# A change to a kernel

A Trainium2 kernel in raw Bass. Each change is traced through the code before it is run; then its result is given, and at the end why.

## The inputs

From the reference program:

~~~python
D_MODEL = 1024
BATCH = 1
SEQ = 256
DEPTH = 1
N_MOD = 6
EPS = 1e-6
GM_CHUNK = 128
GM_HEAD = 128
GM_GROUPS = D_MODEL // GM_HEAD
GM_WIDTH = GM_GROUPS * GM_HEAD
SSM_INNER = 2 * D_MODEL
SSM_HEAD_DIM = 64
SSM_HEADS = SSM_INNER // SSM_HEAD_DIM
SSM_GROUPS = 8
SSM_STATE = 128
SSM_CONV = 4
SSM_CHUNK = 128
CONV_DIM = SSM_INNER + 2 * SSM_GROUPS * SSM_STATE
D_FF = 4 * D_MODEL
IN_SIZES = (GM_WIDTH, GM_WIDTH, SSM_INNER, CONV_DIM, SSM_HEADS, D_MODEL, D_MODEL)
IN_WIDTH = sum(IN_SIZES)
DEPTH_2 = 2
N_MIXERS = 3
D_FF_2 = 2816
LN_EPS = 1e-5
DEEPNORM_ALPHA = (2 * DEPTH_2) ** 0.25
DEEPNORM_BETA = (8 * DEPTH_2) ** -0.25
A_HEADS = 8
A_HEAD_DIM = D_MODEL // A_HEADS
MOBA_BLOCK = 256
MOBA_TOPK = 3
MOBA_Q_CHUNK = 32
REL_BUCKETS = 32
REL_MAX_EXACT = REL_BUCKETS // 2
REL_MAX_DIST = 128
POOL_WINDOWS = (2, 4, 8, 16)
POOL_GROUP = D_MODEL // len(POOL_WINDOWS)
C_HEADS = 4
C_HEAD_DIM = D_MODEL // C_HEADS
C_CONV = 4
C_CHUNK = 64
_drawn_inputs = setup_inputs
def setup_inputs(seed=0):
    out = dict(first_inputs(seed))
    for name, value in second_inputs(seed + 1).items():
        if name != "x":
            out[name + "_2"] = value
    return out
def setup_inputs(seed=0):
    import zlib
    import numpy as np
    out = dict(_drawn_inputs(seed))
    spreads = {}
    factors = {'b_mod': 3.4,
     'gm_norm_w': 22.004,
     'gm_bs': 4.761,
     'conv_b': 8.0,
     'd_skip': 6.682,
     'ssm_norm_w': 6.571,
     'rel_bias_2': 4.799}
    for name, (base, spread) in spreads.items():
        noise = np.random.default_rng([zlib.crc32(name.encode()), seed]).standard_normal(out[name].shape)
        drawn = base * np.exp(spread * noise) if base else spread * noise
        out[name] = jnp.asarray(drawn.astype(out[name].dtype))
    for name, factor in factors.items():
        out[name] = (out[name] * factor).astype(out[name].dtype)
    return out
~~~

## The kernel

This version passes the check below. Parts that the changes do not touch are left out, as marked.

~~~python
import concourse.bass as bass
from concourse import mybir
from contextlib import ExitStack
F32 = mybir.dt.float32
F32R = mybir.dt.float32r
ACT = mybir.ActivationFunctionType
ALU = mybir.AluOpType
AX = mybir.AxisListType
P = 128
T = 256
TT = T // P
D = 1024
KD = D // P
CHUNK = 512
PANEL = 4 * CHUNK
BANKS = 4
# ... lines 17 to 63 left out
STAGES = (
# ... lines 65 to 68 left out
    ("pool_in", 8, 2, "keep"), ("pool_group", 2, 2, "scale"), ("pool_out", 8, 2, "deep"),
# ... lines 70 to 72 left out
NORMED = ("out", "ff2", "down0", "att_out", "down1", "down2", "pool_out", "down3")
SUMMED_AHEAD = tuple(n for n in NORMED if n not in ("out", "att_out", "pool_out"))
WIDE = ("ff1", "gu0", "gu1", "gu2", "gu3")
LONG = ("ff2", "down0", "down1", "down2", "down3")
COUNTED = {
    "activated": ("glu",),
    "multiplied": ("relu2", "glu"),
    "operand": ("relu2", "glu"),
}
URGENT = ("add1", "deep", "keep", "scale")
# ... lines 83 to 87 left out
def before(sem, stage):
    mixed = 4 if sem == "operand" else 0
# ... lines 90 to 97 left out
    for stage, g, p in DENSE[KD:]:
# ... lines 99 to 128 left out
def two_blocks(nc, panels, x_in, c_in, cols_in, heads_in, ws_in, bs_in, wdt_in, rel_in, onehot_in, inv_in,
               skew, cum_rows, out):
    ctx = ExitStack()
    with ctx:
# ... lines 133 to 138 left out
        XS = sb("XS", [P, KD, 2, T])
        st = sb("st", [P, 4, T])
        part = sb("part", [P, 2, T])
        ident = sb("ident", [P, P])
# ... lines 143 to 225 left out
        c_keep = sb("c_keep", [P, D], F32, inv_stack)
        inv_stack.close()
        second.close()
        banks = ctx.enter_context(nc.psum_tensor("banks", [P, 2 * BANKS, CHUNK], F32))
        def sem(name):
            return ctx.enter_context(nc.semaphore(name))
        loaded = [sem(f"panel_loaded_{r}") for r in range(RAW)]
        x_landed = [sem(f"x_landed_{b}") for b in range(4)]
        rows_landed = [sem(f"rows_landed_{r}") for r in range(ROW_SLOTS)]
        panel_hi, panel_lo, half_used = sem("panel_hi"), sem("panel_lo"), sem("half_used")
        taken, activated, multiplied = sem("banks_taken"), sem("activated"), sem("multiplied")
        operand_hi, operand_lo = sem("operand_hi"), sem("operand_lo")
        first_bank_done = sem("first_bank_done")
        half_taken = {name: sem(f"{name}_taken") for name in GROUP_ORDER}
        bank_done, bank_x = sem("bank_done"), sem("bank_x")
        act_step = sem("act_step")
        vec_step = sem("vec_step")
        S = {n: sem(n) for n in (
            "params_loaded c_loaded late_loaded consts_ready c_spread late_panel c_kept c_silu c_rowed c_moved scales_raised "
            "v_folded x_folded x_log rel_hi rel_split v_log mod_used mod_taken ws_loaded dt_got silu_done mix_sum "
            "norm_whole norm_squares stat_log mean_sum x_early squares stat_sums stat_var stat_root stat_mean norm_part norm_centred norm_y norm_hi norm_lo norm_x "
            "ident_r_ready "
            "sgu_vn sgu_vt sgu_vcopy sgu_mix sgu_y sgu_hi sgu_lo ws_masked "
# ... lines 249 to 255 stand in the diff
        block = ctx.enter_context(nc.Block())
        xb = XS[:, :, 0, :]
        sq = XS[:, :, 1, :]
        c_late = xbc[:, 16:20, :].rearrange("p b t -> p (b t)")
        causal = part[:, :, :].rearrange("p a t -> p (a t)")[:, 0:3 * P]
        ev8 = ev[:, :, :, :].rearrange("p a b t -> p (a b) t")
        def decay(n):
            flat = ev[:, :, :, :].rearrange("p a b t -> p (a b t)")
            return flat[:, n % 2 * 6 * P:(n % 2 + 1) * 6 * P]
        def output_bank(n):
            return 5 + 2 * (n % 2)
        def xdt(g, t):
            return XS[:, 4 + 2 * (g % 2) + t, 1, :]
        def stat_bank(stage):
            if stage in ("x", "v"):
                return {"x": 4, "v": 7}[stage]
            return BANKS * ((FIRST_GROUP[INDEX[stage] + 1] - 1) % 2)
        att_group = FIRST_GROUP[INDEX["att_out"]] % 2
        NEAR, FAR = BANKS * att_group, BANKS * (1 - att_group)
        def value_bank(g, t):
            return (NEAR, FAR + 2)[g] + t
        def score_bank(h):
            return FAR + h % 2
        def head_bank(h):
            return NEAR + (2 if h == HEADS - 1 else 3)
        def att_half(i):
            return FIRST_PANEL[INDEX["vals"]] + i // 2, i % 2
# ... lines 283 to 288 stand in the diff
            if not (isinstance(value, int) and value <= 0):
                eng.wait_ge(s, value)
        def groups(eng, s, body):
            n = STAGES[s][2]
            if n >= 4:
                with eng.Fori(0, n // 2) as turn:
                    body(2 * turn, 0, turn)
                    body(2 * turn + 1, 1, turn)
                if n % 2:
                    body(n - 1, 0, None)
            else:
                for g in range(n):
                    body(g, g % 2, None)
        def by_bank(s, g):
            return STAGES[s][0] in NORMED and isinstance(g, int) and g == STAGES[s][2] - 1
        def bank_count(s, b):
            return (BANKS - 1) * NORMED.index(STAGES[s][0]) + b + 1
        def split_slot(s, u, p):
            return (FIRST_PANEL[s] + 2 * u + p) % SPLIT
        def raw_turn(q):
            return (q + MODS) // RAW
        def ahead(s, g, u, turn, p):
            q = FIRST_PANEL[s] + 2 * g + p + SPLIT
            place = FIRST_PANEL[s] + 2 * u + p + SPLIT
# ... lines 313 to 324 left out
        def run(eng, s, split, take_up):
            kb, n, kind = STAGES[s][1:4]
            if kb == 8:
                def body(g, u, turn):
                    split(*ahead(s, g, u, turn, 0))
                    last = kind in URGENT and isinstance(g, int) and g == n - 1
                    if last and STAGES[s][0] in NORMED:
                        take_up(s, g, (FIRST_GROUP[s] + u) % 2)
                    elif last:
# ... lines 334 to 341 left out
            for q in range(FIRST_PANEL[s], FIRST_PANEL[s + 1]):
                a = q + SPLIT
                last = q == FIRST_PANEL[s + 1] - 1
                alone = last and STAGES[s][0] in NORMED
# ... lines 346 to 352 left out
        def split_after(split, stage_name, half):
            q = FIRST_PANEL[INDEX[stage_name] + 1] - 1 + SPLIT
# ... lines 355 to 357 left out
        def _(sp):
            sp.dma_start(c_one[:, :], c_in).then_inc(S["c_loaded"], 16)
            sp.dma_start(rel[0:32, :], rel_in).then_inc(S["rel_loaded"], 16)
            sp.dma_start(onehot[:, :], onehot_in).then_inc(S["rel_loaded"], 16)
            for b in range(0, KD, 2):
                sp.dma_start(xb[:, b:b + 2, :], x_in[:, b:b + 2, :]).then_inc(x_landed[b // 2], 16)
# ... lines 364 to 383 left out
            for g in range(4):
                sp.wait_ge(S["norm_x"], KD * 5 + 2 * (g + 1))
                two = slice(2 * g, 2 * g + 2)
                sp.dma_start(out[:, two, :], xb[:, two, :]).then_inc(S["x_stored"], 16)
            sp.wait_ge(S["x_stored"], 64)
        @block.gpsimd
        def _(pool):
            pool.memset(ident[:, :], 0.0).then_inc(S["consts_ready"], 1)
# ... lines 392 to 396 left out
            pool.affine_select(out=ident[:, :], in_=ident[:, :], compare_op=ALU.not_equal, fill=1.0,
# ... lines 398 to 401 left out
            pool.memset(rel[32:33, :], MASKED).then_inc(S["rel_masked"], 1)
# ... lines 403 to 405 left out
            pool.wait_ge(S["rev_copied"], 7)
            pool.wait_ge(S["rev_other"], 1)
            pool.dma_start(skew.rearrange("q (h t) -> q h t", t=BIAS_COLS), rev[:, :, :]).then_inc(S["rev_stored"], 16)
# ... lines 409 to 425 left out
            def gating(m):
                pool.wait_ge(S["y_skip"], m + 1)
                pool.tensor_tensor(xbc[:, m, :], xbc[:, m, :], z_t[:, m, :], ALU.mult).then_inc(S["y_gated"], 1)
# ... lines 429 to 431 left out
                pool.tensor_tensor(sq[:, m % 4, :], xbc[:, m, :], xbc[:, m, :], ALU.mult).then_inc(S["y_sq"], 1)
# ... lines 433 to 478 left out
            for h in range(HEADS):
                pool.dma_start(near[:, h, :], skewed[:, h * BIAS_COLS:h * BIAS_COLS + T]).then_inc(S["near_loaded"], 16)
            def add_first_group(n):
                k = n - 2
                done = BANKS * SUMMED_AHEAD.index(NORMED[k])
                pool.wait_ge(taken, FIRST_GROUP[INDEX[NORMED[k]]] + 1)
# ... lines 485 to 502 left out
            for i in range(6):
                if NORMED[i + 2] in SUMMED_AHEAD:
                    add_first_group(4 + i)
                if NORMED[i + 2] == "down2":
# ... lines 507 to 511 left out
                for m in range(KD if i < 5 else 0):
                    at = COLS["ln_b"] + KD * i + m
                    pool.tensor_scalar(xb[:, m, :], xb[:, m, :], cols[:, at:at + 1], None, ALU.add)\
                        .then_inc(S["norm_x"], 1)
        @block.tensor
        def _(pe):
            def products(group_u, q, panel_slot, operand, k, starts, stops, chunks=range(4), ready=None, rounded=None, each=None,
                         blocks=range(BANKS), wide=False):
                def wide_product(b, c):
                    bank, at, kk = banks[:, BANKS * group_u + b, :], c * CHUNK + b * P, k + c - chunks[0]
                    pe.matmul(bank, w_hi[:, panel_slot, at:at + P], operand[:, kk, :, :].rearrange("p a t -> p (a t)"),
                              start=starts and c == chunks[0], stop=False)
                    return pe.matmul(bank[:, 0:T], w_lo[:, panel_slot, at:at + P], operand[:, kk, 0, :], start=False,
                                     stop=stops and c == chunks[-1])
                def product(b, c):
# ... lines 527 to 533 left out
                    pe.matmul(acc, w_lo[:, panel_slot, at:at + P], operand[:, kk, 0, :],
                              start=starts and c == chunks[0], stop=False)
                    pe.matmul(acc, w_hi[:, panel_slot, at:at + P], operand[:, kk, 1, :], start=False, stop=False)
                    return pe.matmul(acc, w_hi[:, panel_slot, at:at + P], operand[:, kk, 0, :],
                                     start=False, stop=stops and c == chunks[-1])
                def whole_block(c):
# ... lines 540 to 543 left out
                    for acc, at in accs:
                        pe.matmul(acc, w_lo[:, panel_slot, at:at + P], operand[:, kk, 0, :],
                                  start=starts and c == chunks[0], stop=False)
                        pe.matmul(acc, w_hi[:, panel_slot, at:at + P], operand[:, kk, 0, :], start=False, stop=False)
                    ready(kk + 1)
                    for rest, (acc, at) in zip(rests, accs):
                        last = pe.matmul(rest, w_hi[:, panel_slot, at:at + P], operand[:, kk, 1, :], start=False,
                                         stop=stops and c == chunks[-1])
                    return last
                if each is not None:
                    pe.wait_ge(panel_lo, 2 * q + 1)
                    for b in blocks:
                        for c in range(4):
# ... lines 557 to 561 left out
                            elif c == 3:
# ... lines 563 to 581 left out
            def stage_k8(name, operand, ready=None, rounded=None):
                s = INDEX[name]
                def body(g, u, turn):
                    for p in range(2):
# ... lines 586 to 588 left out
                        if name == "pool_in" and g == 1 and p == 1:
                            products((FIRST_GROUP[s] + u) % 2, FIRST_PANEL[s] + 3, split_slot(s, u, p), operand, 4, False, True,
                                     each=S["pool_block"], blocks=POOL_BLOCKS)
                            continue
                        products((FIRST_GROUP[s] + u) % 2, FIRST_PANEL[s] + 2 * g + p, split_slot(s, u, p), operand, 4 * p,
# ... lines 594 to 609 left out
            def operand_of(name, blocks):
                return lambda k: pe.wait_ge(operand_lo, before("operand", INDEX[name]) + -(-k // blocks))
            def stage_long(name, operand, kb, ready):
                s = INDEX[name]
                for q in range(panels_of(STAGES[s])):
# ... lines 615 to 617 left out
                    for g, chunks in parts.items():
# ... lines 619 to 623 left out
                        products((FIRST_GROUP[s] + g) % 2, FIRST_PANEL[s] + q, (FIRST_PANEL[s] + q) % SPLIT, operand, k,
                                 k == 0, k + len(chunks) == kb, chunks=chunks,
                                 each=bank_done if k + len(chunks) == kb and by_bank(s, g) else None, wide=g == 0)
            def plan_half(q, half, operand, ready=None):
# ... lines 628 to 630 left out
                for h, bank in enumerate(PLAN_BANKS[stage, g]):
# ... lines 632 to 634 left out
                    for b in (2 * h, 2 * h + 1):
                        acc = banks[:, bank, b % 2 * T:b % 2 * T + T]
                        for c in (2 * half, 2 * half + 1):
# ... lines 638 to 641 left out
                            pe.matmul(acc, w_lo[:, q % SPLIT, at:at + P], operand[:, k, 0, :],
                                      start=p == 0 and c == 0 and b % 2 == 0, stop=False)
                            pe.matmul(acc, w_hi[:, q % SPLIT, at:at + P], operand[:, k, 1, :], start=False, stop=False)
                            last = pe.matmul(acc, w_hi[:, q % SPLIT, at:at + P], operand[:, k, 0, :], start=False,
# ... lines 646 to 649 left out
            def front_half(k, half):
                pe.wait_ge(panel_lo, 2 * k + half + 1)
                pe.wait_ge(S["norm_lo"], k + 1)
                if k == 0:
                    pe.wait_ge(S["rev_copied"], 7 if half else 2)
# ... lines 655 to 662 left out
            def stats(n, mean, stage=None):
                b = stat_bank(stage)
                if stage in NORMED:
                    k = NORMED.index(stage)
                    mean_at, square_at = banks[:, b, 0:T], banks[:, b + 1, 0:T]
# ... lines 668 to 672 left out
                    if mean:
                        if not late:
                            whole(mean_at, 0, True)
                        pe.matmul(mean_at, mean_w[:, :], xb[:, KD - 2, :], start=late, stop=False)
                        pe.wait_ge(taken, FIRST_GROUP[INDEX[stage] + 1])
                        last = pe.matmul(mean_at, mean_w[:, :], xb[:, KD - 1, :], start=False, stop=not late)
                        if not late:
                            last.then_inc(S["mean_sum"], 1)
                    if not late:
                        pe.wait_ge(S["norm_squares"], k + 1 - (k > NORMED.index("att_out")))
                        whole(square_at, 1, True)
                    if late:
                        pe.wait_ge(S["squares"], KD * n + KD - 1)
                        pe.matmul(square_at, mean_w[:, :], sq[:, KD - 2, :], start=True, stop=False)
                        whole(mean_at, 0, False).then_inc(S["mean_sum"], 1)
# ... lines 688 to 701 left out
            def busy_border(stage):
                k, bank = NORMED.index(stage) + 1, stat_bank(stage) + 3
# ... lines 704 to 710 left out
            def bias_rows(first, n):
                for h in range(first, first + n):
                    if h == 4:
                        pe.wait_ge(S["c_rowed"], 1)
                    if h in (5, 7):
                        pe.wait_ge(S["rev_copied"], h - 4)
                    if h == 6:
                        pe.wait_ge(S["rev_other"], 1)
                    to = banks[:, REV_BANK[h], :]
                    pe.matmul(to, rel_r[:, 0, h:h + 1].to_broadcast([33, P]), onehot_r[:, :], start=True, stop=False)
                    pe.matmul(to, rel_r[:, 1, h:h + 1].to_broadcast([33, P]), onehot_r[:, :], start=False, stop=True)\
                        .then_inc(S["rev_done"], 1)
# ... lines 723 to 752 left out
            def v_turned(j):
# ... lines 754 to 756 left out
                for m in (2 * j, 2 * j + 1):
                    for t in range(TT):
                        last = pe.transpose(banks[:, 5 + j % 3, (m % 2 * TT + t) * P:(m % 2 * TT + t + 1) * P],
                                            v_t[:, m, t * P:t * P + P], ident[:, :])
# ... lines 761 to 814 left out
            def scores_and_tokens(g):
# ... lines 816 to 822 left out
                for t in range(TT):
                    for m in range(2):
                        last = pe.transpose(banks[:, 4, (2 * t + m) * P:(2 * t + m + 1) * P],
                                            xbc[:, 2 * g + m, t * P:t * P + P], ident[:, :])
# ... lines 827 to 926 left out
            def att_transpose(h):
# ... lines 928 to 930 left out
                for n in range(3):
                    last = pe.transpose(banks[:, NEAR + 2, n * P:n * P + P], probs[:, h % 4, n * P:n * P + P], ident[:, :])
# ... lines 933 to 966 left out
                pe.wait_ge(taken, FIRST_GROUP[s] - 1 + n)
                pe.wait_ge(S["pool_lo"], n + 1)
                for b in POOL_BLOCKS if n else range(BANKS):
                    m = BANKS * (1 - n) + b
                    if n and b == 0:
                        pe.wait_ge(S["pool_lo"], 3)
                    for k in range(2):
                        at = (2 * n + b // 2) * CHUNK + k * T + (b % 2) * P
                        pair = PG[:, m // 2 * 2 + k, :, :]
                        acc = banks[:, pool_bank(n, b), 0:T]
                        pe.matmul(acc, w_lo[:, POOLED % SPLIT, at:at + P], pair[:, 0, :], start=k == 0, stop=False)
                        pe.matmul(acc, w_hi[:, POOLED % SPLIT, at:at + P], pair[:, 1, :], start=False, stop=False)
                        last = pe.matmul(acc, w_hi[:, POOLED % SPLIT, at:at + P], pair[:, 0, :],
                                         start=False, stop=k == 1)
                last.then_inc(half_used, 1)
            def pool_ready(k):
                n, b = (k - 1) // BANKS, (k - 1) % BANKS
                if b == BANKS - 1:
                    pe.wait_ge(taken, FIRST_GROUP[s] + n + 1)
                else:
                    pe.wait_ge(S["pool_y_lo"], (BANKS - 1) * n + b + 1)
            stage_k8("pool_out", H, pool_ready)
            stats(norm[0], True, "pool_out")
# ... lines 990 to 995 stand in the diff
                for half in halves:
                    if half == 0:
                        act.wait_ge(loaded[r], 16 * turn + 16)
                    need(act, half_used, 2 * (q - SPLIT if behind is None else behind) + half + 1)
                    w = slice(half * PANEL // 2, (half + 1) * PANEL // 2)
                    act.activation(w_hi[:, sl, w], raw[:, r, w], ACT.Copy).then_inc(panel_hi, 1)
            def square(s, g, b):
                if b < BANKS - 1:
                    act.wait_ge(bank_x, bank_count(s, b))
                else:
                    act.wait_ge(taken, FIRST_GROUP[s] + g + 1)
                act.activation(sq[:, BANKS * g + b, :], xb[:, BANKS * g + b, :], ACT.Square).then_inc(S["squares"], 1)
            def group_banks(G):
                return banks[:, BANKS * G:BANKS * G + BANKS, 0:T]
            def products_done(s, g):
                act.wait_ge(half_used, 2 * through(s, g))
            def stage(name, post):
                run(act, INDEX[name], split, post)
            def nothing(s, g, G):
                pass
            def keep_rest(s, g, G, to):
                products_done(s, g)
                act.activation(to, banks[:, BANKS * G:BANKS * G + BANKS, T:2 * T], ACT.Copy).then_inc(S["rest_kept"], 1)
            def round_into(dest, blocks=BANKS):
                view = dest[:, :, 0, :].rearrange("p (g b) t -> p g b t", b=blocks)
                def post(s, g, G):
                    act.wait_ge(multiplied, before("multiplied", s) + g + 1)
                    act.activation(view[:, g, :, :], ev[:, G, 0:blocks, :], ACT.Copy).then_inc(operand_hi, 1)
                return post
            def glu_post(s, g, G):
                need(act, operand_lo, before("operand", s) + g - 1)
# ... lines 1027 to 1029 left out
                round_into(HH, 2)(s, g, G)
            def relu2_post(s, g, G):
                need(act, operand_lo, before("operand", s) + g - 1)
                keep_rest(s, g, G, ev[:, G, :, :])
                round_into(HH)(s, g, G)
            def squares_post(s, g, G):
                if by_bank(s, g):
                    act.preload_act_table_set("natural_log_exp_and_others")
                    for b in range(BANKS):
                        if b == BANKS - 1 and STAGES[s][0] in SUMMED_AHEAD:
                            split_after(split, STAGES[s][0], 0)
                        square(s, g, b)
                    return
                act.wait_ge(taken, FIRST_GROUP[s] + g + 1)
                act.activation(by_group(sq)[:, g, :, :], by_group(xb)[:, g, :, :], ACT.Square)\
                    .then_inc(S["squares"], BANKS)
            act.wait_ge(S["tiny_set"], 2)
            def load_table(func):
                act.activation(tiny[:, 1:2], tiny[:, 0:1], func).then_inc(act_step, 1)
            def root(n):
                load_table(ACT.Sqrt)
                act.wait_ge(S["stat_var"], n + 1)
                act.activation(st[:, 1, :], st[:, 1, :], ACT.Sqrt).then_inc(S["stat_root"], 1)
# ... lines 1053 to 1059 stand in the diff
                    act.wait_ge(S["stat_var"], n + 1)
                    act.activation(st[:, 1, :], st[:, 1, :], ACT.Ln).then_inc(S["stat_log"], 1)
                    act.wait_ge(S["stat_log"], n - 3)
                else:
                    act.wait_ge(S["stat_sums"], n + 1)
                    act.activation(st[:, 1, :], banks[:, stat_bank(stage_name) + 1, 0:T], ACT.Ln, bias=tiny[:, 2:3])\
                        .then_inc(S["stat_var"], 1)
                    act.wait_ge(S["stat_var"], n + 1)
                act.activation(st[:, 2, :], st[:, 1, :], ACT.Exp, scale=-0.5).then_inc(S["stat_root"], 1)
            def norm_rounded(k, src, bias, stage_name):
                for m in range(KD):
                    act.wait_ge(S["norm_y"], KD * k + m + 1)
                    if bias is None:
                        ins = act.activation(H[:, m, 0, :], src[:, m, :], ACT.Copy)
                    else:
                        ins = act.activation(H[:, m, 0, :], src[:, m, :], ACT.Identity, bias=bias[:, m:m + 1])
                    ins.then_inc(S["norm_hi"], 1)
                    if m == 3:
                        split_after(split, stage_name, 1)
            def rev_copy(h):
                act.wait_ge(S["rev_done"], h + 1)
                act.activation(rev[:, h, :], banks[:, REV_BANK[h], :], ACT.Copy).then_inc(S["rev_copied"], 1)
            def x_square(b):
                act.wait_ge(x_landed[b // 2], 16)
                act.activation(sq[:, b:b + 2, :], xb[:, b:b + 2, :], ACT.Square).then_inc(S["squares"], 2)
# ... lines 1085 to 1095 left out
            act.activation(st[:, 1, :], st[:, 1, :], ACT.Ln).then_inc(S["x_log"], 1)
            act.wait_ge(S["x_log"], 1)
            act.activation(st[:, 2, :], st[:, 1, :], ACT.Exp, scale=-0.5).then_inc(S["stat_root"], 1)
# ... lines 1099 to 1117 left out
            act.activation(ident_r[:, :], ident[:, :], ACT.Copy).then_inc(S["ident_r_ready"], 1)
            act.wait_ge(S["late_loaded"], 32)
            act.activation(wdt_r[:, :, 0, :], wdt[:, :, :], ACT.Copy).then_inc(S["wdt_hi"], 1)
            def bank_ready(stage, g, h):
                if stage in ("v", "u"):
                    act.wait_ge(half_used, 2 * KD - (stage == "v"))
                elif h == 0:
# ... lines 1125 to 1127 left out
            def evict(dest, func, stage, g, h, scale=1.0):
                bank_ready(stage, g, h)
                at = BANKS * g + 2 * h
                act.activation(dest[:, at:at + 2, :].rearrange("p b t -> p (b t)"), banks[:, PLAN_BANKS[stage, g][h], :],
                               func, scale=scale).then_inc(half_taken[stage], 1)
            def v_squares(g, h):
                act.wait_ge(half_taken["v"], taken_count("v", g, h))
                at = BANKS * g + 2 * h
                act.activation(sq[:, at:at + 2, :], v_t[:, at:at + 2, :], ACT.Square).then_inc(S["squares"], 2)
            def first_taps(g, h):
# ... lines 1138 to 1140 left out
                for b in (2 * h, 2 * h + 1):
                    m = BANKS * g + b
                    w, c0 = COLS["conv_w"] + CONV * m + CONV - 1, COLS["conv_b"] + m
                    act.activation(ev[:, n % 2, b, :], banks[:, PLAN_BANKS["xbc", g][h], b % 2 * T:b % 2 * T + T],
                                   ACT.Identity, bias=cols[:, c0:c0 + 1], scale=cols[:, w:w + 1])\
# ... lines 1146 to 1150 left out
            def copy_turned(j):
                act.wait_ge(S["sgu_vt"], j + 1)
                act.activation(v_nat[:, 2 * j:2 * j + 2, :, :].rearrange("p m t d -> p (m t d)"),
                               banks[:, 5 + j % 3, :], ACT.Copy).then_inc(S["sgu_vcopy"], 1)
            def sgu_rounded(j):
                act.wait_ge(S["sgu_y"], j + 1)
                act.activation(YA[:, 2 * j:2 * j + 2, 0, :], u_t[:, 2 * j:2 * j + 2, :], ACT.Copy).then_inc(S["sgu_hi"], 1)
            def logs_and_roots():
# ... lines 1159 to 1163 left out
                act.activation(st[:, 1, :], st[:, 1, :], ACT.Ln).then_inc(S["v_log"], 1)
                act.wait_ge(S["v_log"], 1)
                act.activation(st[:, 2, :], st[:, 1, :], ACT.Exp, scale=-0.5).then_inc(S["stat_root"], 1)
# ... lines 1167 to 1169 left out
            def decay_gaps(n):
                act.wait_ge(rows_landed[n % ROW_SLOTS], 16 * (n // ROW_SLOTS) + 16)
                for r in range(2):
                    h = 2 * n + r
                    for t, (at, size) in enumerate(((0, T), (T, P))):
                        gaps = rows[:, n % ROW_SLOTS, 3 * P * r + at:3 * P * r + at + size]
                        act.activation(gaps, gaps, ACT.Relu, bias=dtv[:, 4, t, h:h + 1], scale=-1.0)\
                            .then_inc(S["decay_gaps"], 1)
            owed = None
            for q in range(KD - SPLIT, FILL):
# ... lines 1180 to 1187 left out
                if n == 15:
                    act.wait_ge(S["cum_done"], 1)
                    act.activation(cum_row[:, :], banks[0:32, 6, 0:3 * P], ACT.Copy).then_inc(S["cum_copied"], 1)
                for half in range(2):
# ... lines 1192 to 1196 left out
                    if ends and name == "z":
                        if g == 0 and half == 0:
                            act.wait_ge(S["rev_stored"], 16)
# ... lines 1200 to 1229 left out
            def decays(n):
# ... lines 1231 to 1235 left out
                act.activation(decay(n), rows[:, n % ROW_SLOTS, :], ACT.Exp, scale=-1.0).then_inc(S["exp_done"], 1)
            def y_roots(first, count):
# ... lines 1238 to 1241 left out
                act.activation(st[:, at:at + count, :], st[:, at:at + count, :], ACT.Ln).then_inc(S["y_log"], count)
                act.wait_ge(S["y_log"], first + count)
                act.activation(st[:, at:at + count, :], st[:, at:at + count, :], ACT.Exp, scale=-0.5)\
                    .then_inc(S["y_root"], count)
            def y_hi(g):
                act.wait_ge(S["y_f"], 2 * (g + 1))
                act.activation(YB[:, 2 * g:2 * g + 2, 0, :], xbc[:, 2 * g:2 * g + 2, :], ACT.Copy).then_inc(S["y_hi"], 1)
            act.wait_ge(S["sgu_lo"], 4)
            for n in range(PAIRS):
# ... lines 1251 to 1253 left out
                elif n + 1 < PAIRS:
# ... lines 1255 to 1274 left out
            for q in range(AT["branch_ssm", 0, 0], len(DENSE)):
# ... lines 1276 to 1279 left out
                for half in range(2):
                    if p == 3:
                        view = MX[:, BANKS * g + 2 * half:BANKS * g + 2 * half + 2, 0, :]
                        act.wait_ge(S["mix_sum"], 2 * g + half + 1)
                        act.activation(view, ev8[:, BANKS * g + 2 * half:BANKS * g + 2 * half + 2, :], ACT.Copy, scale=0.5)\
# ... lines 1285 to 1296 left out
            norm_rounded(2, xb, None, "ff2")
            norms = [3]
            def layer_norm(stage_name, last=False):
                border_root(norms[0] + 1, True, stage_name)
                at = COLS["ln_b"] + KD * (norms[0] - 3)
                if not last:
                    norm_rounded(norms[0], xb, cols[:, at:at + KD], stage_name)
                else:
                    for m in range(KD):
                        act.wait_ge(S["norm_y"], KD * norms[0] + m + 1)
                        act.activation(xb[:, m, :], xb[:, m, :], ACT.Identity, bias=cols[:, at + m:at + m + 1])\
# ... lines 1308 to 1323 left out
            def probs_turned(h):
# ... lines 1325 to 1327 left out
                act.activation(probs_t[:, h % 4, :], banks[:, NEAR + 2, 0:3 * P], ACT.Copy).then_inc(S["pt_copied"], 1)
            def head_rounded(h):
                act.wait_ge(S["o_done"], h + 1)
                act.activation(AO[:, h, 0, :], banks[:, head_bank(h), 0:T], ACT.Copy).then_inc(S["o_hi"], 1)
            for i in range(14):
# ... lines 1333 to 1336 left out
                if i in (3, 7):
                    for t in range(TT):
                        act.activation(v_tok[:, t, i // 4 * CHUNK:i // 4 * CHUNK + CHUNK], banks[:, value_bank(i // 4, t), :],
                                       ACT.Copy).then_inc(S["v_copied"], 1)
# ... lines 1341 to 1344 left out
            for b in range(BANKS):
# ... lines 1346 to 1349 left out
                act.activation(sq[:, b, :], xb[:, b, :], ACT.Square).then_inc(S["squares"], 1)
# ... lines 1351 to 1357 left out
            def pool_kept():
                s = INDEX["pool_in"]
                products_done(s, 0)
                act.activation(pu[:, BANKS:KD, PAD:], group_banks(FIRST_GROUP[s] % 2), ACT.Copy).then_inc(taken, 1)
            def pool_pair_kept(w):
# ... lines 1363 to 1368 left out
                act.activation(pu[:, 2 * w:2 * w + 2, PAD:], banks[:, bank:bank + 2, 0:T], ACT.Copy)\
                    .then_inc(S["pool_kept"] if w else taken, 1)
            def pool_rounded(n):
                b = (slice(BANKS, KD), slice(2, 4), slice(0, 2))[n]
                act.wait_ge(S["pool_f"], n + 1)
                act.activation(PG[:, b, 0, :], pooled[:, b, :], ACT.Copy).then_inc(S["pool_hi"], 1)
            def pool_scaled(n):
                act.wait_ge(half_used, 2 * POOLED + n + 1)
                for b in range(BANKS):
                    at = COLS["pool_scale"] + BANKS * (1 - n) + b
                    act.activation(H[:, BANKS * n + b, 0, :], banks[:, pool_bank(n, b), 0:T], ACT.Copy,
                                   scale=cols[:, at:at + 1]).then_inc(S["pool_y_hi"], 1)
# ... lines 1381 to 1400 left out
        def _(vec):
# ... lines 1402 to 1433 left out
            def both_parts(s, g, G, to):
                vec.wait_ge(S["rest_kept"], wide_before(s) + g + 1)
                vec.tensor_tensor(to, group_banks(G), to, ALU.add).then_inc(taken, 1)
            def keep_post(dest):
                def post(s, g, G):
                    products_done(s, g)
                    vec.tensor_copy(by_group(dest[:, :, :])[:, g, :, :], group_banks(G)).then_inc(taken, 1)
                return post
            def lo_into(dest, blocks=BANKS):
                view = dest.rearrange("p (g b) a t -> p g b a t", b=blocks)
                def post(s, g, G):
                    vec.wait_ge(operand_hi, before("operand", s) + g + 1)
# ... lines 1446 to 1448 left out
            def glu_post(s, g, G):
                both_parts(s, g, G, ev[:, G, :, :])
                vec.wait_ge(activated, before("activated", s) + g + 1)
                vec.scalar_tensor_tensor(ev[:, G, 0:2, :], ev[:, G, 0:2, :], 0.5, ev[:, G, 2:BANKS, :], ALU.mult, ALU.mult)\
                    .then_inc(multiplied, 1)
                lo_into(HH[:, 0:22, :, :], 2)(s, g, G)
            def relu2_post(s, g, G):
                both_parts(s, g, G, ev[:, G, :, :])
                vec.wait_ge(taken, FIRST_GROUP[s] + g + 1)
                vec.scalar_tensor_tensor(ev[:, G, :, :], ev[:, G, :, :], 0.0, ev[:, G, :, :], ALU.max, ALU.mult)\
                    .then_inc(multiplied, 1)
                lo_into(HH[:, :, :, :])(s, g, G)
            def deep_x(m, e):
                return vec.scalar_tensor_tensor(xb[:, m, :], xb[:, m, :], ALPHA, e, ALU.mult, ALU.add)
            def added_x(m, e):
                return vec.tensor_tensor(xb[:, m, :], xb[:, m, :], e, ALU.add)
            def gated_x(col):
                def new_x(m, e):
                    return vec.scalar_tensor_tensor(xb[:, m, :], e, mod[:, col + m:col + m + 1], xb[:, m, :],
                                                    ALU.mult, ALU.add)
                return new_x
            def add_block(name, m):
                k = NORMED.index(name)
# ... lines 1472 to 1479 left out
            def add_square(name):
                k = NORMED.index(name)
# ... lines 1482 to 1500 left out
            def stage_x(name, new_x, biased=0, more_x=None, own_split=None):
                def take_up(s, g, G):
                    if biased:
                        vec.wait_ge(S["norm_x"], KD * biased)
                    if by_bank(s, g):
                        last_group(name, g, G, new_x)
                        if name in SUMMED_AHEAD:
                            split_after(split, name, 0)
                        else:
                            split_half(FIRST_PANEL[s + 1], 1)
                        return
                    products_done(s, g)
                    if name in LONG:
                        for b in range(BANKS):
                            new_x(BANKS * g + b, banks[:, BANKS * G + b, 0:T]).then_inc(S["x_first"], 1)
                        for b in range(BANKS):
                            vec.wait_ge(S["x_first"], BANKS * LONG.index(name) + b + 1)
                            last = more_x(BANKS * g + b, banks[:, BANKS * G + b, T:2 * T])
                    else:
                        for b in range(BANKS):
                            last = new_x(BANKS * g + b, banks[:, BANKS * G + b, 0:T])
                    last.then_inc(taken, 1)
                    if name not in SUMMED_AHEAD:
                        for m in (1, 2, 3):
                            add_block(name, m)
                run(vec, INDEX[name], own_split or (split if name in SUMMED_AHEAD else split_but_last(name)), take_up)
            def centred(stage, m):
                vec.tensor_tensor(xb[:, m, :], xb[:, m, :], banks[:, stat_bank(stage), 0:T], ALU.subtract)\
# ... lines 1529 to 1537 stand in the diff
                    step(vec.scalar_tensor_tensor(st[:, 1, :], banks[:, b + 1, 0:T], eps, st[:, 3, :], ALU.add, ALU.subtract))
                    vec.tensor_scalar(st[:, 1, :], st[:, 1, :], eps, None, ALU.max).then_inc(S["stat_var"], 1)
                else:
                    vec.tensor_scalar(st[:, 1, :], banks[:, b, T:2 * T], eps, None, ALU.add).then_inc(S["stat_var"], 1)
            def inverse_root(n):
                vec.wait_ge(S["stat_root"], n + 1)
# ... lines 1544 to 1552 stand in the diff
                    if bias is None:
                        ins = vec.tensor_tensor(H[:, m, 1, :], dest[:, m, :], H[:, m, 0, :], ALU.subtract)
                    else:
                        ins = vec.scalar_tensor_tensor(H[:, m, 1, :], dest[:, m, :], bias[:, m:m + 1], H[:, m, 0, :],
                                                       ALU.add, ALU.subtract)
                    ins.then_inc(S["norm_lo"], 1)
                if mean:
                    centred(stage_name, 2)
                    centred(stage_name, 3)
                vec.wait_ge(S["stat_root"], k + 2)
                for m in range(KD + 1):
                    if m == 5 or m == 3 and stage_name not in SUMMED_AHEAD:
# ... lines 1565 to 1571 stand in the diff
                    if m > 1 and operand:
                        lo(m - 1)
            def mod_panel(n, between=None):
                pair = (KD + n, n) if n < KD else (2 * n, 2 * n + 1)
                if n < MODS_IN_GATES:
                    q = PLAN.index(("mod", n, 0))
                    vec.wait_ge(loaded[q % RAW], 16 * (q // RAW) + 16)
                    panel, by = raw[:, q % RAW, :], c_row[:, :]
                else:
                    vec.wait_ge(S["late_panel"], 16 * (n - MODS_IN_GATES + 1))
                    vec.wait_ge(S["c_kept"], 1)
                    panel, by = late_w[:, :], c_keep[:, :]
                for c, m in enumerate(pair):
                    weights = panel[:, c * D:c * D + D]
                    if n == 0 and c == 1:
                        between()
                    last = vec.scalar_tensor_tensor(weights, weights, 1.0, by, ALU.mult, ALU.mult,
                                                    accum_out=mod[:, m:m + 1])
                last.then_inc(S["mod_used"], 1)
                vec.wait_ge(S["mod_used"], n + 1)
                at = COLS["b_mod"]
                both = slice(n, KD + n + 1, KD) if n < KD else slice(2 * n, 2 * n + 2)
                vec.tensor_tensor(mod[:, both], mod[:, both], cols[:, at:at + 48][:, both], ALU.add).then_inc(S["mod_taken"], 1)
            def x_scaled(m):
                vec.scalar_tensor_tensor(ev8[:, m, :], xb[:, m, :], mod[:, KD + m:KD + m + 1], st[:, 2, :], ALU.mult,
                                         ALU.mult).then_inc(S["norm_y"], 1)
# ... lines 1598 to 1603 left out
            vec.wait_ge(S["rel_loaded"], 32)
            vec.wait_ge(S["rel_masked"], 1)
# ... lines 1606 to 1611 left out
            vec.wait_ge(S["rev_done"], 2)
            vec.tensor_copy(rev[:, 1, :], banks[:, REV_BANK[1], :]).then_inc(S["rev_other"], 1)
# ... lines 1614 to 1638 left out
            def dt_argument():
# ... lines 1640 to 1644 left out
                vec.scalar_tensor_tensor(scratch, y_v, -1.0, y_v, ALU.mult, ALU.min).then_inc(S["dt_y"], 1)
# ... lines 1646 to 1650 left out
            def dt_and_a():
# ... lines 1652 to 1654 left out
                vec.scalar_tensor_tensor(a_v, dt_v, -1.0, ea[:, :].unsqueeze(1).to_broadcast([P, TT, 32]),
                                         ALU.mult, ALU.mult).then_inc(S["dt_a"], 1)
            def running_sums():
                vec.wait_ge(S["cum_done"], 1)
                vec.tensor_scalar(run_sum, banks[:, 5, 0:64].rearrange("p (t h) -> p t h", t=TT), 1.0, None, ALU.mult)\
                    .then_inc(S["cum_got"], 1)
            def v_normed():
                vec.wait_ge(S["stat_root"], 2)
                for m in range(KD):
                    at = COLS["gm_norm"] + m
                    vec.scalar_tensor_tensor(v_t[:, m, :], v_t[:, m, :], cols[:, at:at + 1], st[:, 2, :], ALU.mult,
                                             ALU.mult).then_inc(S["sgu_vn"], 1)
            def sgu_gated(j):
# ... lines 1668 to 1670 left out
                vec.tensor_tensor(u_t[:, two, :], mixed, u_t[:, two, :], ALU.mult).then_inc(S["sgu_y"], 1)
# ... lines 1672 to 1675 left out
            def other_taps(g, h):
                n = GROUP_ORDER["xbc"].index(g)
                bank = PLAN_BANKS["xbc", g][h]
                for tap in range(CONV - 2, -1, -1):
# ... lines 1680 to 1684 left out
                    for b in (2 * h, 2 * h + 1):
                        w = COLS["conv_w"] + CONV * (BANKS * g + b) + tap
                        last = vec.scalar_tensor_tensor(ev[:, n % 2, b, back:T], banks[:, bank, b % 2 * T:b % 2 * T + T - back],
                                                        cols[:, w:w + 1], ev[:, n % 2, b, back:T], ALU.mult, ALU.add)
# ... lines 1689 to 1725 left out
            def decayed_scores(n):
# ... lines 1727 to 1729 left out
                vec.tensor_tensor(two, two, cb[:, n // 2 % 2, :].unsqueeze(1).to_broadcast([P, 2, 3 * P]),
                                  ALU.mult).then_inc(S["m_done"], 1)
            def causal_scores(g):
# ... lines 1733 to 1735 left out
                vec.tensor_tensor(cb[:, g % 2, :], banks[:, 6, 0:3 * P], causal, ALU.mult).then_inc(S["cb_copied"], 1)
            def tokens_times_dt(g):
# ... lines 1738 to 1740 left out
                for t in range(TT):
                    vec.tensor_tensor(xdt(g, t).rearrange("p (h d) -> p h d", h=4),
                                      banks[:, 4, t * T:t * T + T].rearrange("p (h d) -> p h d", h=4),
                                      dtv[:, 2, t, 4 * g:4 * g + 4].unsqueeze(2).to_broadcast([P, 4, HP]),
                                      ALU.mult).then_inc(S["xdt_done"], 1)
            def skip(m):
                at = COLS["d_skip"] + m
                vec.wait_ge(S["y_done"], m + 1)
                vec.scalar_tensor_tensor(xbc[:, m, :], xbc[:, m, :], cols[:, at:at + 1], banks[:, output_bank(m), 0:T],
                                         ALU.mult, ALU.add).then_inc(S["y_skip"], 1)
            def y_variance(g):
# ... lines 1752 to 1754 left out
                vec.tensor_scalar(st[:, g % 4, :], banks[:, 3, 0:T], EPS, None, ALU.add).then_inc(S["y_var"], 1)
            def y_normed(g):
                vec.wait_ge(S["y_root"], g + 1)
                for m in (2 * g, 2 * g + 1):
                    at = COLS["ssm_norm"] + m
                    vec.scalar_tensor_tensor(xbc[:, m, :], xbc[:, m, :], cols[:, at:at + 1], st[:, g % 4, :],
                                             ALU.mult, ALU.mult).then_inc(S["y_f"], 1)
# ... lines 1762 to 1768 left out
            def gate_times(g, h):
# ... lines 1770 to 1772 left out
                vec.scalar_tensor_tensor(gate_a[:, two, :], gate_a[:, two, :], 1.0, half_banks("branch_gm", g, h),
                                         ALU.add, ALU.mult).then_inc(half_taken["branch_gm"], 1)
            def mixed(g, h):
# ... lines 1776 to 1778 left out
                vec.scalar_tensor_tensor(ev8[:, two, :], gate_b[:, two, :], 1.0, half_banks("branch_ssm", g, h),
                                         ALU.add, ALU.mult).then_inc(half_taken["branch_ssm"], 1)
                vec.wait_ge(half_taken["branch_ssm"], 2 * g + h + 1)
                vec.tensor_tensor(ev8[:, two, :], ev8[:, two, :], gate_a[:, two, :], ALU.add).then_inc(S["mix_sum"], 1)
            def mixed_rest(g, h):
                two = slice(BANKS * g + 2 * h, BANKS * g + 2 * h + 2)
                vec.wait_ge(operand_hi, 2 * g + h + 1)
                vec.scalar_tensor_tensor(MX[:, two, 1, :], ev8[:, two, :], 0.5, MX[:, two, 0, :], ALU.mult, ALU.subtract)\
# ... lines 1787 to 1845 left out
            apply_norm(2, xb, cols[:, COLS["final"]:COLS["final"] + KD], None, "ff2")
            norms = [3]
            def layer_norm(stage_name, i, last=False):
                k = norms[0]
                at = KD * i
                variance(k + 1, True, LN_EPS, stage_name)
                apply_norm(k, xb, cols[:, COLS["ln_g"] + at:COLS["ln_g"] + at + KD],
                           cols[:, COLS["ln_b"] + at:COLS["ln_b"] + at + KD], stage_name, True, not last)
# ... lines 1854 to 1860 left out
            vec.wait_ge(S["near_loaded"], 16 * HEADS)
            def biased_scores(h):
# ... lines 1863 to 1866 left out
                vec.scalar_tensor_tensor(pr[:, 0:P], b[:, 0:P], SCALE, near[:, h, P:T], ALU.mult, ALU.add)\
                    .then_inc(S["s_biased"], 1)
                vec.scalar_tensor_tensor(pr[:, P:3 * P], b[:, P:3 * P], SCALE, near[:, h, :], ALU.mult, ALU.add)\
# ... lines 1870 to 1874 left out
                vec.tensor_scalar(sm[:, h, 2:4], sm[:, h, 0:2], -1.0, None, ALU.mult).then_inc(S["s_max"], 1)
            def normed_probs(h):
# ... lines 1877 to 1879 left out
                vec.tensor_scalar(pr[:, 0:P], pr[:, 0:P], sm[:, h, 6:7], None, ALU.mult)
                vec.tensor_scalar(pr[:, P:3 * P], pr[:, P:3 * P], sm[:, h, 7:8], None, ALU.mult).then_inc(S["p_norm"], 1)
# ... lines 1882 to 1915 left out
            def pool_means(*pairs):
                edge = max(WINDOWS)
                vec.wait_ge(S["inv_loaded"], 16)
                for w in pairs:
                    b, sums = slice(2 * w, 2 * w + 2), pw[:, LEVEL[w]:LEVEL[w] + 2, PAD:]
                    mark(vec.tensor_tensor(pooled[:, b, 0:edge], sums[:, :, 0:edge],
                                           inv[:, w, :].unsqueeze(1).to_broadcast([P, 2, edge]), ALU.mult))
                    step(vec.scalar_tensor_tensor(pooled[:, b, edge:T], sums[:, :, edge:T], 1.0 / WINDOWS[w],
                                                  pu[:, b, PAD + edge:], ALU.mult, ALU.subtract))
# ... lines 1925 to 1931 left out
            def pool_scaled(n):
                for b in range(BANKS):
                    at = COLS["pool_scale"] + BANKS * (1 - n) + b
                    vec.wait_ge(S["pool_y_hi"], BANKS * n + b + 1)
                    vec.scalar_tensor_tensor(H[:, BANKS * n + b, 1, :], banks[:, pool_bank(n, b), 0:T], cols[:, at:at + 1],
                                             H[:, BANKS * n + b, 0, :], ALU.mult, ALU.subtract)\
# ... lines 1938 to 2043 left out
~~~

## The check

Each version is built for the chip and then run in the instruction-level simulator with its race detector on. The run must end, and the outputs must be finite and agree with the reference within bounds. A version can fail by a data race, a semaphore race, a deadlock, NaN or inf, wrong values, a read of memory that it has not written, or a refusal by the build. The simulator fills memory that was never written with NaN and refuses most reads of bytes that still belong to an earlier tile. The race detector takes semaphore waits and drains, with what follows from them, as order. Queue order serves between TensorE's matmuls and transposes, except in the row-tile case below; on another engine it does not order a compute instruction's write after an earlier compute instruction's read, whatever the distance. It also counts as data races, when nothing orders them, two engines on one PSUM bank and 32-partition quadrant, reads included; two matmuls from different row tiles of one tiling mode into one bank and quadrant; and two Pool instructions in which different Q7 cores both read or both write the same 16 partitions, the cores being counted from each operand's start partition. A wait on an engine's compute instruction covers its earlier compute instructions. Most reads of SBUF or PSUM bytes last written under another tensor's name are refused, padding included.

## Change 1, to the kernel above

~~~diff
--- before.py
+++ after.py
@@ -249,7 +249,7 @@
             "wdt_hi wdt_lo dt_raw dt_y dt_exp dt_one dt_ln dt_ea dt_a bs_clear bs_rounded bs_split y_log cum_done cum_got cum_copied cum_stored decay_gaps "
             "cb_done cb_copied xt_done xdt_done exp_done causal_clear causal_set m_done y_done y_skip "
             "y_gated y_sq y_added y_sums y_var y_root y_f y_hi y_lo "
-            "rest_kept x_first rel_loaded rel_masked rev_done rev_copied rev_other rev_stored near_loaded "
+            "rest_kept mean_kept tail_centred x_first rel_loaded rel_masked rev_done rev_copied rev_other rev_stored near_loaded "
             "conv_first conv_tap tiny_set v_copied s_done s_biased s_max p_exp p_norm "
             "pt_done pt_copied o_done o_hi o_lo "
             "pool_hi pool_lo pool_f pads_clear pool_block pool_kept pool_y_hi pool_y_lo inv_loaded x_stored").split()}
@@ -283,6 +283,8 @@
         POOLED = FIRST_PANEL[INDEX["pool_group"]]
         def pool_bank(n, b):
             return BANKS * ((FIRST_GROUP[INDEX["pool_group"]] + n) % 2) + b
+        def tail_bank(m):
+            return banks[:, BANKS - stat_bank(NORMED[-1]) + m - BANKS, 0:T]
         def by_group(t):
             return t.rearrange("p (g b) t -> p g b t", b=BANKS)
         def need(eng, s, value):
@@ -990,6 +992,10 @@
             busy_border("pool_out")
             norm[0] += 1
             feed_forward(3)
+            pe.wait_ge(S["mean_kept"], 1)
+            for m in range(BANKS, KD):
+                pe.matmul(tail_bank(m), ident[:, :], xb[:, m, :], start=True, stop=False)
+                pe.matmul(tail_bank(m), ident[:, :], st[:, 0, :], start=False, stop=True).then_inc(S["tail_centred"], 1)
         @block.scalar
         def _(act):
             def split(q, r, sl, turn, behind=None, halves=(0, 1)):
@@ -1053,7 +1059,12 @@
             def border_root(n, mean, stage_name):
                 if mean:
                     act.wait_ge(S["mean_sum"], n - 3)
-                    act.activation(st[:, 3, :], banks[:, stat_bank(stage_name), 0:T], ACT.Square).then_inc(S["stat_mean"], 1)
+                    mean_at = banks[:, stat_bank(stage_name), 0:T]
+                    if stage_name == NORMED[-1]:
+                        act.activation(st[:, 0, :], mean_at, ACT.Copy, scale=-1.0).then_inc(S["mean_kept"], 1)
+                        act.wait_ge(S["mean_kept"], 1)
+                        mean_at = st[:, 0, :]
+                    act.activation(st[:, 3, :], mean_at, ACT.Square).then_inc(S["stat_mean"], 1)
                 if stage_name not in SUMMED_AHEAD:
                     split_after(split, stage_name, 0)
                 if mean:
@@ -1529,9 +1540,13 @@
                     .then_inc(S["norm_centred"], 1)
             def variance(n, mean, eps, stage=None):
                 if mean:
-                    vec.wait_ge(S["stat_mean"], n - 3)
+                    if stage == NORMED[-1]:
+                        vec.wait_ge(S["mean_kept"], 1)
+                    else:
+                        vec.wait_ge(S["stat_mean"], n - 3)
                     centred(stage, 0)
                     centred(stage, 1)
+                    vec.wait_ge(S["stat_mean"], n - 3)
                 vec.wait_ge(S["stat_sums"], n + 1)
                 b = stat_bank(stage)
                 if mean:
@@ -1544,9 +1559,12 @@
                 step(vec.reciprocal(st[:, 2, :], st[:, 1, :]))
             def apply_norm(k, dest, scale, bias, stage_name, mean=False, operand=True):
                 def scaled(m):
-                    if mean:
+                    from_bank = not operand and m >= BANKS
+                    if from_bank:
+                        vec.wait_ge(S["tail_centred"], m - BANKS + 1)
+                    elif mean:
                         vec.wait_ge(S["norm_centred"], KD * (k - 3) + m + 1)
-                    vec.scalar_tensor_tensor(dest[:, m, :], xb[:, m, :], scale[:, m:m + 1], st[:, 2, :], ALU.mult,
+                    vec.scalar_tensor_tensor(dest[:, m, :], tail_bank(m) if from_bank else xb[:, m, :], scale[:, m:m + 1], st[:, 2, :], ALU.mult,
                                              ALU.mult).then_inc(S["norm_y"], 1)
                 def lo(m):
                     vec.wait_ge(S["norm_hi"], KD * k + m + 1)
@@ -1565,7 +1583,7 @@
                         split_after(split, stage_name, m // 2 - 1)
                     if m < KD:
                         scaled(m)
-                    if mean and m + 4 < KD:
+                    if mean and operand and m + 4 < KD:
                         centred(stage_name, m + 4)
                     if m == 0 and operand:
                         lo(0)
~~~

### Trace

1. The diff, hunk by hunk.
 - Names: adds semaphores `mean_kept` and `tail_centred`.
 - `tail_bank(m)`: a view of `banks`, 256 fp32 columns, bank chosen from `stat_bank("down3")`.
 - PE: after `feed_forward(3)`, waits `mean_kept` >= 1, then two matmuls per m = 4..7 from `ident`, `xb[:, m]` and `st[:, 0]`, with one increment of `tail_centred` each.
 - ACT `border_root`: for down3, copies -mean to `st[:, 0, :]`, increments and waits `mean_kept`, and squares from SBUF into `st[:, 3, :]`.
 - VectorE `variance`: for down3 waits `mean_kept` before `centred` 0 and 1; `stat_mean` is waited after them.
 - `scaled(m)`: with `operand` false and m >= 4, reads `tail_bank(m)` after `tail_centred`.
 - `apply_norm`: `centred(stage_name, m + 4)` is skipped when `operand` is false.

2. Bank numbers. `stat_bank("down3")` is `BANKS * ((FIRST_GROUP[...+1] - 1) % 2)`, so 0 or 4. With 0, `tail_bank` gives 4 - 0 + m - 4 = m, banks 4..7. With 4, it gives m - 4, banks 0..3. The mean is in bank `b` and the squares in `b + 1`, both in the other half. No index leaves 0..7, and each m has a bank of its own. The view is 1 KiB per partition, within one 2 KiB bank.

3. Who last used the tail banks? down3 covers eight blocks in two groups of four. The statistics take the second group's half, so the tail half held group 0. Its readers are in `take_up`: `new_x(...)` reads columns 0:T and `more_x(...)` reads T:2T, on VectorE, then `last.then_inc(taken, 1)`. `stats` has `pe.wait_ge(taken, FIRST_GROUP[INDEX[stage] + 1])` before its last mean product. That value counts the groups through down3 that raise `taken`, so VectorE's reads of group 0 precede the tail matmuls. The body of `feed_forward` is left out, but its down3 statistics must issue before the new wait, since they raise `mean_sum`. GpSimd cannot touch PSUM, so it is no third party.

4. Inputs of the tail matmuls. `xb[:, 4..7]` are written by VectorE's last group, and PE reads them as mean inputs behind the same `taken` wait. `ident` is filled by Pool at the start and already serves the transposes; it is made with the plain `sb("ident", [P, P])`, with no closing stack named. `st[:, 0, :]` is written by ACT, and `mean_kept` rises on that instruction's completion. `ident`, `XS` and `st` are all allocated with the default dtype; `ident_r` exists as a separate rounded copy, and `mean_w` is already multiplied with `xb`. K = 128, M = 128 and N = 256 fit the array and the one-bank limit.

5. Accumulation. For m = 4: `start=True, stop=False` with `xb[:, 4, :]`, then `start=False, stop=True` with `st[:, 0, :]`. The Trainium skill's PSUM page says the opening matmul clears the written-bits over the whole bank and overwrites, and the next one adds where bits are set. The result is x - mean, since `scale=-1.0` negates the copy. The stale group 0 values in columns T:2T are not read. Each group has its own bank, so no start clears another's bits.

6. ACT trip for down3. It waits `mean_sum`, reads bank `b` in the Copy and raises `mean_kept` to 1; it waits for 1, then squares `st[:, 0, :]`. The wait closes the read after write on ACT. (-mean) squared equals mean squared, so `st[:, 3, :]` keeps its meaning. Only this stage increments `mean_kept`, once, so `>= 1` has one way of being met. Earlier users of `st[:, 0, :]`, such as `y_normed` with `st[:, g % 4, :]`, end before their results feed the branch products and the whole second block, which precede this `mean_sum`. Among the printed lines no later writer of slot 0 appears.

7. Do ACT and VectorE meet in bank `b`? `centred` reads bank `b` on VectorE. It used to follow `stat_mean`; now it follows `mean_kept`, which completes after ACT's only read of that bank. The later Square reads SBUF. PE does not write the mean bank after `mean_sum` in the printed lines; squares go to `b + 1`. Lines 688 to 701 are left out, but `stat_mean` itself never waited for more PE work than `mean_sum`, so the new wait supplies the same PE order. The question closes at `mean_at = st[:, 0, :]`.

8. Does the earlier `centred` overwrite `xb[:, 0]` or `xb[:, 1]` under a reader? PE's mean reads precede `mean_sum`; ACT's squares of `xb` precede its Copy on the same queue, and a wait on an engine's compute instruction covers its earlier compute instructions. So `mean_kept` carries both. The PE tail reads blocks 4..7 only, disjoint from blocks 0..3 that VectorE centres. `vec.wait_ge(S["stat_mean"], n - 3)` then stands before the read of `st[:, 3, :]`. For other stages the second wait is already satisfied.

9. `apply_norm` trips with `operand` false. `variance` centres 0 and 1; the prelude centres 2 and 3. Trips m = 0..3 wait `norm_centred` at 8(k-3) + m + 1, and the four increments reach 8(k-3) + 4: enough. Trip m = 4 waits `tail_centred` >= 1, m = 5 waits 2, m = 7 waits 4; PE makes exactly four increments. m = 8 does nothing in `scaled`. Is any other call made with `operand` false? The printed ff2 call leaves the default True, and `layer_norm` passes `not last`; the end value of `norm_centred` therefore falls short only at the last norm.

10. In-place write. `scaled(4)` reads the bank and writes `xb[:, 4, :]`, which PE read as a moving operand. `tail_centred` is on the second matmul, and the Trainium skill's tensor-engine page says MATMULs start and end in program order, so the first has finished reading too. ACT's Square reading `xb[:, 4, :]` is ordered through `mean_kept`, PE and `tail_centred`. While VectorE reads bank m, PE can only be writing a later m's bank.

11. Operand legality. The new `scalar_tensor_tensor` has one PSUM tensor (`tail_bank`), one SBUF tensor (`st[:, 2, :]`) and a pointer scalar. The skill's PSUM page permits at most one PSUM tensor input on VectorE, and an fp32 read is aligned. ACT's Copy with a scale reads PSUM and writes fp32 SBUF.

12. Cycles. PE waits on ACT's `mean_kept`; ACT waits on `mean_sum`, issued by PE earlier. VectorE's tail waits need PE, which needs only `mean_kept`. ACT's later waits on `stat_var` need VectorE, whose `variance` needs `mean_kept`, `stat_mean` and `stat_sums`, all issued before the tail matmuls or independent of them. Final bias: ACT waits `norm_y` at 8k + m + 1, and all eight `scaled` calls still raise it, so `norm_x` and the stores proceed.

13. Weighing. Bank choice, counts, signs and operand rules close. The riskiest access is VectorE's overwriting of `xb[:, m]` after reading `tail_bank(m)`; it closes at `vec.wait_ge(S["tail_centred"], m - BANKS + 1)`. The bank reuse closes at the `taken` wait in `stats`. What remains is the left-out body of `feed_forward` and any unseen use of `st[:, 0]`. The forecast is that the version passes.

Verdict before the run: it passes the check (chance of passing: 87 in 100).

### Result

The version passed the check.

## Why change 1 passed

A near version failed with a data race:

~~~text
PsumBankConflict: PSUM bank conflict (core 0): DVE READ(banks) and the earlier Activation READ(banks) both use PSUM bank 4, partitions 0-31, and nothing orders them: the earlier instruction is Activation instruction #1020 and engine DVE is only synchronized with Activation instructions through #1019.
Prior Instruction I-11706 : ACT Activation out=[dt.float32@st_set:[[1024, 128], [1, 256]]] in=[dt.float32@banks_set+2048:[[4096, 128], [1, 256]], 0, -1, 0] func=ActivationFunctionType.Copy  update:S[mean_kept]++1
[cut]
~~~

From that version to this one:

~~~diff
--- before.py
+++ after.py
@@ -1060,8 +1060,10 @@
                 if mean:
                     act.wait_ge(S["mean_sum"], n - 3)
-                    act.activation(st[:, 3, :], banks[:, stat_bank(stage_name), 0:T], ACT.Square).then_inc(S["stat_mean"], 1)
-                if stage_name == NORMED[-1]:
-                    act.activation(st[:, 0, :], banks[:, stat_bank(stage_name), 0:T], ACT.Copy, scale=-1.0)\
-                        .then_inc(S["mean_kept"], 1)
+                    mean_at = banks[:, stat_bank(stage_name), 0:T]
+                    if stage_name == NORMED[-1]:
+                        act.activation(st[:, 0, :], mean_at, ACT.Copy, scale=-1.0).then_inc(S["mean_kept"], 1)
+                        act.wait_ge(S["mean_kept"], 1)
+                        mean_at = st[:, 0, :]
+                    act.activation(st[:, 3, :], mean_at, ACT.Square).then_inc(S["stat_mean"], 1)
                 if stage_name not in SUMMED_AHEAD:
                     split_after(split, stage_name, 0)
@@ -1539,7 +1541,11 @@
             def variance(n, mean, eps, stage=None):
                 if mean:
-                    vec.wait_ge(S["stat_mean"], n - 3)
+                    if stage == NORMED[-1]:
+                        vec.wait_ge(S["mean_kept"], 1)
+                    else:
+                        vec.wait_ge(S["stat_mean"], n - 3)
                     centred(stage, 0)
                     centred(stage, 1)
+                    vec.wait_ge(S["stat_mean"], n - 3)
                 vec.wait_ge(S["stat_sums"], n + 1)
                 b = stat_bank(stage)
~~~

The place most easily broken was the mean's PSUM bank, which ACT and VectorE both read. ACT now reads it once, in `act.activation(st[:, 0, :], mean_at, ACT.Copy, scale=-1.0).then_inc(S["mean_kept"], 1)`, and the Square takes `mean_at = st[:, 0, :]`. VectorE's `centred(stage, 0)` follows `vec.wait_ge(S["mean_kept"], 1)`, so ACT's last read of the bank has completed.

In the near version the Square raised `stat_mean` first and the Copy then read the same bank, while VectorE waited only on `stat_mean`. The message gives the Copy with `update:S[mean_kept]` as instruction #1020 and has DVE synchronized through #1019, likely that Square. The DVE reader is not named; likely it is the first `centred`. The offset +2048 in a row of 4096 is bank 4, so the tail banks are 0 to 3, clear of the mean and squares banks 4 and 5.

The rule, that two engines on one bank and quadrant collide even when both read, is in the message, the stated check and the Trainium skill's PSUM page. The second `stat_mean` wait still protects the read of `st[:, 3, :]`, and `tail_centred` protects the tail reads and in-place writes.

On a chip. No chip run of this version is shown, and a pass in the simulator leaves that open.

The trace in hindsight. The forecast was right. Step 7 decided it: the bank is released at `mean_kept`, after ACT's only read. Step 4 is false in "PE reads them as mean inputs behind the same `taken` wait": in the printed mean branch the direct reads are of blocks 6 and 7, and block 6 is read before that wait. The tail matmuls are still safe, since they are issued after it. Step 2 left the half open; the message's bank 4 gives tail banks 0 to 3. Steps 3, 6 and 7 rested partly on left-out lines (`feed_forward`, later uses of `st[:, 0, :]`, PE writes after `mean_sum`), and step 8 did not treat Pool's part in the sums; the pass settles these doubts for the simulator only.

To carry over. When a change adds a second read of a PSUM bank on one engine, check that the semaphore releasing the bank to another engine shows the last such read complete, as an increment on that read or on a later compute instruction of that engine does, even if both engines only read. The remaining work can take the value from SBUF.
